# A change to a kernel

A Trainium2 kernel in raw Bass. Each change is traced through the code before it is run; then its result is given, and at the end why.

## The inputs

From the reference program:

~~~python
D_MODEL = 1024
BATCH = 1
SEQ = 512
DEPTH = 1
DEC_BATCH = 8
DEC_SEQ = 1
PAST_LEN = 1024
PAGE_SIZE = 128
LRU_WIDTH = D_MODEL // 2
LRU_BLOCKS = 8
LRU_BLOCK = LRU_WIDTH // LRU_BLOCKS
CONV_WIDTH = 4
LRU_C = 8.0
N_HEADS = 8
N_KV_HEADS = 2
HEAD_DIM = 64
Q_PER_KV = N_HEADS // N_KV_HEADS
ATTN_WIDTH = N_HEADS * HEAD_DIM
KV_WIDTH = N_KV_HEADS * HEAD_DIM
WINDOW = 128
BLOCK = 128
MIX_WIDTH = LRU_WIDTH + ATTN_WIDTH
IN_WIDTH = 2 * LRU_WIDTH + ATTN_WIDTH + 2 * KV_WIDTH
SPLITS = (LRU_WIDTH, 2 * LRU_WIDTH, 2 * LRU_WIDTH + ATTN_WIDTH, 2 * LRU_WIDTH + ATTN_WIDTH + KV_WIDTH)
N_GROUPS = 4
EXPERTS_PER_GROUP = 8
N_EXPERTS = N_GROUPS * EXPERTS_PER_GROUP
TOP_K = 2
D_EXPERT = D_MODEL // 4
DEEPNORM_ALPHA = (2.0 * DEPTH) ** 0.25
DEEPNORM_BETA = (8.0 * DEPTH) ** -0.25
LN_EPS = 1e-5
RMS_EPS = 1e-6
kernel_name = 'hymba_rglru_swa_sink_hier_moe_deepnorm_step'
~~~

The reference program's inputs, by name, type and shape:

~~~text
x_prompt: float32 [1, 512, 1024]
x_sample: float32 [8, 1, 1024]
c_prompt: float32 [1, 1024]
c_sample: float32 [8, 1024]
state_conv: float32 [1, 8, 3, 512]
state_h: float32 [1, 8, 512]
cache_k: float32 [1, 8, 128, 2, 64]
cache_v: float32 [1, 8, 128, 2, 64]
w_ada: float32 [1, 1024, 6144]
b_ada: float32 [1, 6144]
w_in: float32 [1, 1024, 1792]
conv_w: float32 [1, 4, 512]
conv_b: float32 [1, 512]
w_rg_a: float32 [1, 8, 64, 64]
b_rg_a: float32 [1, 8, 64]
w_rg_x: float32 [1, 8, 64, 64]
b_rg_x: float32 [1, 8, 64]
lru_lambda: float32 [1, 512]
sinks: float32 [1, 8]
g_lru: float32 [1, 512]
g_attn: float32 [1, 512]
w_out: float32 [1, 1024, 1024]
ln1_g: float32 [1, 1024]
ln1_b: float32 [1, 1024]
w_group: float32 [1, 1024, 4]
b_group: float32 [1, 4]
w_router: float32 [1, 4, 1024, 8]
b_router: float32 [1, 4, 8]
w_gate: float32 [1, 32, 1024, 256]
w_up: float32 [1, 32, 1024, 256]
w_down: float32 [1, 32, 256, 1024]
ln2_g: float32 [1, 1024]
ln2_b: float32 [1, 1024]
~~~

## The kernel

This version passes the check below. Parts that the changes do not touch are left out, as marked.

~~~python
import concourse.bass as bass
from concourse import mybir
from contextlib import ExitStack
F32 = mybir.dt.float32
BF16 = mybir.dt.bfloat16
I32 = mybir.dt.int32
U32 = mybir.dt.uint32
ALU = mybir.AluOpType
ACT = mybir.ActivationFunctionType
AX = mybir.AxisListType
P = 128
D = 1024
KD = D // P
T = 512
NS = 8
NT = T + NS
TT = T // P
HALF = 256
NC = NS + 1
W = 512
FW = W // P
INW = 1792
CW = 4
LB = 64
NH, NKV, HD = 8, 2, 64
G = NH // NKV
WIN = 128
NG, EPG, NE = 4, 8, 32
DE = 256
CAP = 64
NPAIR = NE // 2
MAXSTEP = (2 * NT + (CAP - 1) * NPAIR) // CAP
RING = 4
AHEAD = RING - 1
TURNS = (MAXSTEP + RING - 1) // RING
MINTURNS = NPAIR // RING
NSTEP = RING * TURNS + RING
ALPHA = 2.0 ** 0.25
LN_EPS = 1e-5
RMS_EPS = 1e-6
SCALE = HD ** -0.5
NEG = -1e30
NOWHERE = 1 << 20
CONV = T + CW - 1 + NS * CW
XC = CONV - (CW - 1)
S0 = T + CW - 1
XH = XC // 2
def build(nc, A, O):
    ctx = ExitStack()
    with ctx:
# ... lines 51 to 57 left out
        def place(name, shape, off, dt=F32):
            return nc.alloc_sbuf_tensor_at(name, shape, dt, offset=off)
        def row(name, shape, region, off, dt=F32):
            return place(name, shape, at[region] + off, dt)
        def small(name, shape, dt=F32):
            n = 1
            for s in shape[1:]:
                n *= s
            n *= 2 if dt == BF16 else 4
            t = place(name, shape, small_at[0], dt)
            small_at[0] += (n + 31) // 32 * 32
            assert small_at[0] <= nc.sbuf_usable_end, small_at
            return t
        late_at = [27648]
        def late(name, shape, dt=F32):
            n = 4
            for d in shape[1:]:
                n *= d
            t = row(name, shape, "w", late_at[0], dt)
            late_at[0] += (n + 31) // 32 * 32
            assert late_at[0] <= size["w"]
            return t
        x_tok = row("x_tok", [P, TT + 1, D], "x", 0)
        hT = row("hT", [P, KD, NT], "h", 0)
        yT = row("yT", [P, 2 * FW, NT], "y", 0)
        xb = row("xb", [P, 2, CONV], "w", 0)
        xc = row("xc", [P, 3, XC], "w", 4384)
# ... lines 85 to 93 left out
        X = row("X", [P, RING, D], "w", 0)
        XT = row("XT", [P, 2, KD, P], "w", 16384)
# ... lines 96 to 102 left out
        ps = row("ps", [P, 2, WIN + 1], "m", 12320)
        psT = row("psT", [P, 2, P], "m", 13376)
        qz = row("qz", [P, NS, 32], "m", 14400)
        pnd = row("pnd", [NS, 2, P], "m", 15424)
        pnm = row("pnm", [P, 2, NS], "m", 16448)
        knv = row("knv", [NS, 2, P], "m", 16512)
        klast = row("klast", [P, P], "m", 17536)
        tails = row("tails", [20, FW, P], "m", 18048)
        mod = row("mod", [P, 5, D], "m", 0)
        sq = row("sq", [P, 2 * FW, NT], "h", 0)
        smod = row("smod", [NS, 4, D], "h", 0)
        ada = row("ada", [P, 4, 2048], "r", 0)
        first = [ada[:, j, :] for j in range(4)] + [row(f"ada_w{j}", [P, 2048], "w", 8192 * j)[:, :] for j in range(2)] + [
            row(f"ada_m{j}", [P, 2048], "m", 8192 * j)[:, :] for j in range(2)]
        win = row("win", [P, 3, KD, 256], "r", 32768)
        crow = row("crow", [NC, D], "r", 57344)
        csil = row("csil", [NC, D], "r", 61440)
        fill = row("fill", [P, 2 * NSTEP], "r", 65536, I32)
        prm = row("prm", [40, P], "r", 66784)
# ... lines 122 to 126 left out
        mT = row("mT", [P, 2, KD, NC], "r", 97472)
        qT = row("qT", [P, FW, NT], "r", 71744)
        kTz = row("kTz", [P, NKV, 2, T], "r", 57344)
        vtok = row("vtok", [P, TT, P], "r", 65536)
        kvT = row("kvT", [P, 2, NT], "r", 67584)
        PT = row("PT", [P, 2, NKV, G * P], "r", 80064)
# ... lines 133 to 138 left out
        LGT = row("LGT", [NG + NE, NT], "r", 90112)
        rs = row("rs", [P, 264], "r", 96448)
        gb = row("gb", [P, D], "r", 67584)
        EXW = 2 * KD * DE + 2 * D
        GU = 2 * KD * DE
        SETS = 3
# ... lines 145 to 147 left out
        yout = row("yout", [P, 2, D], "w", 0)
        ident = small("ident", [P, P])
        mask = small("mask", [P, 2, P])
        tri = small("tri", [P, P], BF16)
        ones_bf = small("ones_bf", [P, P], BF16)
        ones = small("ones", [P, 32])
        iota_e = small("iota_e", [P, NE])
        iota_i = small("iota_i", [P, NE], I32)
        pair_id = small("pair_id", [P, TT + 1, 2, 2], I32)
        bsel = small("bsel", [P, 2, NS])
        par = small("par", [P, 40])
        stT = small("stT", [P, FW, 32])
        sp4 = small("sp4", [P, 2, FW])
        spt = small("spt", [P, 6, FW])
        tail_in = small("tail_in", [P, FW, 20])
        sinks8 = small("sinks8", [P, 2, NH])
        sink_s = small("sink_s", [P, 2])
        mx = small("mx", [P, 2, NH])
        nb = small("nb", [P, 2, NH])
        es = small("es", [P, 2, NH])
        sums = small("sums", [P, 2, NH])
# ... lines 169 to 191 left out
        LG = row("LG", [P, TT + 1, NG + NE], "y", 11776)
# ... lines 193 to 208 left out
        B = [ctx.enter_context(nc.psum_tensor(f"B{i}", [P, 512], F32)) for i in range(8)]
        m_dram = nc.dram_tensor("m_dram", (NC, 6, D), F32).ap()
        h_dram = nc.dram_tensor("h_dram", (NT, D), F32).ap()
        x1_dram = nc.dram_tensor("x1_dram", (NT, D), F32).ap()
        y_dram = nc.dram_tensor("y_dram", (2 * NT, D), F32).ap()
        table = nc.dram_tensor("table", (2 * NSTEP * CAP, 2), I32).ap()
        def sem(name):
            return ctx.enter_context(nc.semaphore(name))
# ... lines 217 to 237 left out
        snb_ready, sexp_done, sP_ready, sPT_ps, sPT_ready, sO_ps, sO_stored = (sem(n) for n in (
            "snb_ready", "sexp_done", "sP_ready", "sPT_ps", "sPT_ready", "sO_ps", "sO_stored"))
        S_ps, S_masked, nb_ready, exp_done, rden_ready, P_ready, Pv_ready = (sem(n) for n in (
            "S_ps", "S_masked", "nb_ready", "exp_done", "rden_ready", "P_ready", "Pv_ready"))
        PT_ps, PT_ready, O_ps, O_stored = (sem(n) for n in ("PT_ps", "PT_ready", "O_ps", "O_stored"))
        sq_ready, ss_sum_ps, ms_ready, rs_ready, rT_ready = (sem(n) for n in (
            "sq_ready", "ss_sum_ps", "ms_ready", "rs_ready", "rT_ready"))
        yg_ready, L_ps, A_ps, L_ready, A_used = (sem(n) for n in (
            "yg_ready", "L_ps", "A_ps", "L_ready", "A_used"))
# ... lines 247 to 264 left out
        ORDER = [0, 8, 1, 9, 2, 10, 3, 11, 12, 13, 4, 5, 6, 7]
        WCH = [0, 4, 1, 5, 6, 2, 3]
        GELU_AT, K_AT = 10, 8
        LAST = [max(q for q in range(len(ORDER)) if ORDER[q] // 2 == c) for c in WCH]
        HALVES = [(0, HALF), (HALF, NT - HALF)]
        TILES = [(t, P) for t in range(TT)] + [(TT, NS)]
        MIX = [(i, t, P if t < TT else NS) for i, t in enumerate([*range(TT - 1), TT, TT - 1])]
        block = ctx.enter_context(nc.Block())
        def pair_rows(ap):
            return ap.rearrange("(p k) n -> p k n", k=KD)
# ... lines 275 to 278 left out
        def _(sp):
# ... lines 280 to 301 left out
            def load_expert(e, p, q, parts=(True, True)):
                got = w_in[p % SETS]
                to = wex[p % SETS]
                if isinstance(e, int):
                    g, u_, d = (w[e].rearrange("p k f -> p (k f)") for w in (wg_d, wu_d, wd_d))
                else:
                    g, u_, d = (w[bass.ds(e, 1)].rearrange("a p k f -> p (a k f)") for w in (wg_d, wu_d, wd_d))
                if parts[0]:
                    sp.dma_start(to[:, q, 0:KD * DE], g).then_inc(got, 16)
                    sp.dma_start(to[:, q, KD * DE:GU], u_).then_inc(got, 16)
                if parts[1]:
                    sp.dma_start(to[:, q, GU:EXW], d).then_inc(down_in[p % SETS], 16)
            md = m_dram.rearrange("i a n -> i (a n)")
            def store_modulation(r, rows_):
                sp.wait_ge(m_ready, 2 * r)
                for g in range(4):
                    c0 = r * 2048 + g * 512
                    sp.dma_start(md[:, c0:c0 + 512], rows_[32 * g:32 * g + NC, :]).then_inc(m_stored, 16)
# ... lines 320 to 326 left out
            store_modulation(2, m_sb2)
            sp.wait_ge(sO_stored, 2)
            sp.wait_ge(state_done, 16 * 8)
            sp.wait_ge(cache_done, 16 * 3)
            sp.wait_ge(m_stored, 16 * 8)
            for n, i in enumerate((2, 4, 3)):
                sp.dma_start(mod[:, n, :], m_dram[NS:NC, i, :].broadcast_to((P, D))).then_inc(mod_in, 16)
            sp.dma_start(mod[:, 3, :], A["ln1_g"].broadcast_to((P, D))).then_inc(mod_in, 16)
            sp.dma_start(mod[:, 4, :], A["ln1_b"].broadcast_to((P, D))).then_inc(mod_in, 16)
            sp.wait_ge(ada_used, 24)
            sp.wait_ge(win_ps, 2 * len(ORDER))
            for q in range(2):
                load_expert(q, 0, q)
            sp.wait_ge(ss_sum_ps, 1)
            for n, i in enumerate((2, 4, 3)):
                sp.dma_start(smod[:, n, :], m_dram[0:NS, i, :]).then_inc(smod_in, 16)
            sp.wait_ge(O_stored, 2 * TT)
            sp.dma_start(wr[:, :, 0:NG], pair_rows(A["w_group"][0])).then_inc(wr_in, 16)
            for g in range(NG):
# ... lines 346 to 362 left out
            for n, a in ((3, "ln2_g"), (4, "ln2_b")):
                sp.dma_start(mod[:, n, :], A[a].broadcast_to((P, D))).then_inc(lnp_in, 16)
            sp.wait_ge(steps_ready, 1)
            def load_pair(i, j):
                last_step = sp.value_load(pend_i[0:1, bass.ds(SETS * i + (j - SETS), 1)], min_val=1, max_val=MAXSTEP)
                for half, done in enumerate((gu_ps, y_ps)):
                    sp.wait_ge(done, last_step)
                    for q in range(2):
                        load_expert(2 * SETS * i + (2 * j + q), j, q, (half == 0, half == 1))
# ... lines 372 to 377 left out
            sp.wait_ge(y_ps, last_step)
            sp.dma_start(mod[:, 0, :], m_dram[NS:NC, 5, :].broadcast_to((P, D))).then_inc(lnp_in, 16)
            sp.dma_start(smod[:, 3, :], m_dram[0:NS, 5, :]).then_inc(lnp_in, 16)
            sp.dma_start(x_tok[:, 0:TT, :], x1_dram[0:T, :].rearrange("(t p) d -> p t d", p=P)).then_inc(lnp_in, 16)
# ... lines 382 to 394 left out
        def _(pool):
            steps = [0]
            def link(ins):
                steps[0] += 1
                ins.then_inc(pool_step, 1)
                pool.wait_ge(pool_step, steps[0])
            def step(ins):
                steps[0] += 1
                ins.then_inc(pool_step, 1)
# ... lines 404 to 433 left out
            for j in range(4):
                pool.dma_start(b_row[32 * j:32 * j + NC, :, :],
                               A["b_ada"].rearrange("a (r j n) -> a r j n", r=3, j=4)[:, 0:2, j, :].broadcast_to((NC, 2, 512))).then_inc(brow_in, 16)
            wa = A["w_ada"][0].rearrange("(p k) n -> p k n", k=KD)
            for j in range(KD, 3 * KD - 4):
# ... lines 439 to 450 left out
            def late_bias_and_states():
                pool.wait_ge(win_ps, 2 * len(ORDER))
                link(pool.memset(b_row2[:, :], 0.0))
                for j in range(4):
                    pool.dma_start(b_row2[32 * j:32 * j + NC, :],
                                   A["b_ada"].rearrange("a (r j n) -> a r j n", r=3, j=4)[:, 2, j, :].broadcast_to((NC, 512))).then_inc(brow_in, 16)
                pool.wait_ge(vt_ready, 4)
                rows_ = tails[:, :, :].rearrange("r f p -> r (f p)")
# ... lines 459 to 499 left out
            def counted(*values):
                values = [v if isinstance(v, int) else pool.to_reg(v) for v in values]
                pool.wait_ge(tab_init, 16)
                return values if len(values) > 1 else values[0]
            def gather(j, s, n):
                pool.tensor_copy(gidx[:, j:j + 1], idx_all[:, bass.ds(s, 1), 0]).then_inc(idx_ready, 1)
                pool.wait_ge(idx_ready, counted(n + 1))
                pool.indirect_dma_start(X[:, j, :], None, h_dram[:, :],
                                        bass.IndirectOffsetOnAxis(ap=gidx[:, j:j + 1], axis=0),
                                        bounds_check=NT - 1, oob_is_err=False).then_inc(X_in[j], 16)
            def scatter(j, s):
                outputs = counted(s + 1)
                pool.wait_ge(y_v, outputs)
                pool.wait_ge(y_a, outputs)
                pool.tensor_copy(sidx[:, j:j + 1], idx_all[:, bass.ds(s, 1), 1]).then_inc(idx_ready, 1)
                pool.wait_ge(idx_ready, counted(AHEAD + 2 * s + 2))
                pool.indirect_dma_start(y_dram[:, :], bass.IndirectOffsetOnAxis(ap=sidx[:, j:j + 1], axis=0),
                                        yo[:, j, :], None, bounds_check=2 * NT - 1,
                                        oob_is_err=False).then_inc(y_out[j], 16)
            def turn(i, peeled):
                for j in range(RING):
                    s = RING * i + j
                    if not (peeled and j == 0):
                        pool.wait_ge(XT_ps, counted(2 * s))
                    gather((j + AHEAD) % RING, s + AHEAD, AHEAD + 2 * s)
                    scatter(j, s)
# ... lines 526 to 549 left out
        def _(act):
            steps = [0]
            def link(ins):
                steps[0] += 1
                ins.then_inc(act_step, 1)
                act.wait_ge(act_step, steps[0])
# ... lines 556 to 563 left out
            act.dma_start(stt_in[24:32, :], A["state_h"][0]).then_inc(small_in, 16)
            act.dma_start(sinks8[:, 0, :], A["sinks"].broadcast_to((P, NH))).then_inc(small_in, 16)
            act.wait_ge(consts, 1)
            for j in range(4):
# ... lines 568 to 593 left out
            def copy_cached_keys():
                for n in range(2):
                    act.wait_ge(kcT_ps, n + 1)
                    act.activation(kbT[:, 4 * n:4 * n + 4, 0:WIN], B[6 + n][:, :].rearrange("p (b w) -> p b w", w=WIN),
                                   ACT.Copy).then_inc(kcT_ready, 1)
            def sample_exponentials():
                act.wait_ge(snb_ready, 1)
                for n in range(2):
                    act.activation(sv[:, 3, n:n + 1], sink_s[:, 0:1], ACT.Exp, bias=sv[:, 2, n:n + 1]).then_inc(sexp_done, 1)
                for n in range(2):
                    act.activation(ps[:, n, :], ps[:, n, :], ACT.Exp, scale=SCALE, bias=sv[:, 2, n:n + 1],
                                   accum_out=sv[:, 4, n:n + 1]).then_inc(sexp_done, 1)
            for q, f in enumerate(ORDER):
                b0 = (q % 2) * 2
                if q < K_AT and q % 2 == 0:
                    act.wait_ge(win_ps, 2 * q + 1)
                    if f >= 2:
                        act.wait_ge(xc_ready, f - 1)
                    act.activation(xb[:, f % 2, CW - 1:CW - 1 + HALF], B[b0][:, 0:HALF], ACT.Copy).then_inc(zin_ready, 1)
                    act.wait_ge(win_ps, 2 * q + 2)
                    act.activation(xb[:, f % 2, CW - 1 + HALF:CW - 1 + T], B[b0 + 1][:, 0:T - HALF], ACT.Copy).then_inc(zin_ready, 1)
                    act.activation(xb[:, f % 2, S0 + CW - 1:CONV:CW], B[b0 + 1][:, T - HALF:NT - HALF], ACT.Copy).then_inc(zin_ready, 1)
                elif q < K_AT:
                    for h, (c0, cn) in enumerate(HALVES):
                        act.wait_ge(win_ps, 2 * q + h + 1)
                        act.activation(qT[:, f - 8, c0:c0 + cn], B[b0 + h][:, 0:cn], ACT.Copy).then_inc(q_ready, 1)
                elif q < GELU_AT:
                    if q == K_AT:
                        act.wait_ge(kz_zero, 2)
                        act.wait_ge(tab_init, 16)
                    for h, (c0, cn) in enumerate(HALVES):
                        act.wait_ge(win_ps, 2 * q + h + 1)
                        if q == K_AT:
                            cp = min(cn, T - c0)
                            for kv in range(NKV):
                                for half in range(2):
                                    act.activation(kTz[64 * half:64 * half + 64, kv, half, c0:c0 + cp],
                                                   B[b0 + h][64 * kv:64 * kv + 64, 0:cp], ACT.Copy)
                        act.activation(kvT[:, q - K_AT, c0:c0 + cn], B[b0 + h][:, 0:cn], ACT.Copy).then_inc(kv_ready, 1)
                else:
# ... lines 634 to 645 left out
            for f in range(FW):
                act.activation(sq[:, f, :], yT[:, f, :], ACT.Square).then_inc(sq_ready, 1)
            def exps(b):
                keys = slice(0, 2 * P) if b else slice(P, 2 * P)
                act.wait_ge(nb_ready, 2 * (b + 1))
                act.activation(es[:, b % 2, :], es[:, b % 2, :], ACT.Exp).then_inc(exp_done, 1)
                for h in range(NH):
                    act.activation(Pm[b % 3][:, h, keys], Pm[b % 3][:, h, keys], ACT.Exp, scale=SCALE,
                                   bias=nb[:, b % 2, h:h + 1], accum_out=sums[:, b % 2, h:h + 1]).then_inc(exp_done, 1)
            def pt_count(b):
                return 0 if b == 0 else 2 + 4 * (b - 1)
            def evacuate_PT(b):
                first = pt_count(b)
                kbs = (0, 1) if b else (1,)
                for n, (kb, kv) in enumerate((kb, kv) for kv in range(NKV) for kb in kbs):
                    act.wait_ge(PT_ps, first + n + 1)
                    if b and n == 0:
                        act.wait_ge(O_ps, b)
                    act.activation(PT[:, kb, kv, :], B[4 + n % 2][:, :], ACT.Copy).then_inc(PT_ready, 1)
            for b in range(TT + 1):
                if b < TT:
                    exps(b)
                if b >= 1:
                    evacuate_PT(b - 1)
            act.wait_ge(sO_stored, 2)
            act.wait_ge(O_stored, 2 * TT)
            for f in range(FW, 2 * FW):
                act.activation(sq[:, f, :], yT[:, f, :], ACT.Square).then_inc(sq_ready, 1)
            act.wait_ge(ms_ready, 1)
            act.activation(rs[:, :], rs[:, :], ACT.Sqrt).then_inc(rs_ready, 1)
            def mixer_out(i, t, n):
                act.wait_ge(L_ps, i + 1)
                if i >= 2:
                    act.wait_ge(h2_ready, i - 1)
                for c in range(2):
                    src = B[c][:, :] if t < TT else B[7][32 * c:32 * c + n, :]
                    act.activation(u[0:n, i % 2, c * 512:(c + 1) * 512], src, ACT.Copy, scale=rT[0:n, t, 0:1]).then_inc(L_ready, 1)
            def xhat(i, t, n):
                act.wait_ge(var_ready, i + 1)
                act.activation(st1[0:n, 1:2], st1[0:n, 0:1], ACT.Sqrt).then_inc(std_ready, 1)
                act.wait_ge(norm_ready, i + 1)
                act.activation(x_tok[0:n, t, :], u[0:n, i % 2, :], ACT.Identity, scale=st1[0:n, 2:3],
                               bias=st1[0:n, 3:4]).then_inc(xhat_ready, 1)
            def copy_h2T(i, t, n):
                act.wait_ge(h2T_ps, 2 * i + 2)
                act.activation(h2T[:, 4:8, t * P:t * P + n], B[5][:, :].rearrange("p (k m) -> p k m", m=P)[:, :, 0:n], ACT.Copy).then_inc(h2T_a, 1)
# ... lines 692 to 703 left out
            def copy_XT(s, n):
                act.wait_ge(XT_ps, 2 * n + 2)
                act.activation(XT[:, s % 2, 4:8, :], B[1][:, :].rearrange("p (k m) -> p k m", m=P), ACT.Copy).then_inc(XT_a, 1)
            def turn(i, peeled):
                for j in range(RING):
                    n = RING * i + j
                    act.wait_ge(gu_ps, n + 1)
                    act.activation(silu_g[:, :], B[2 + j % 2][:, 0:DE], ACT.Silu).then_inc(silu_done, 1)
                    act.wait_ge(zT_ps, n + 1)
                    act.activation(zT[:, :, :], B[4][:, 0:2 * P].rearrange("p (k m) -> p k m", m=P), ACT.Copy).then_inc(zT_ready, 1)
                    copy_XT(j + 1, n + 1)
                    act.wait_ge(y_ps, n + 1)
                    if not peeled:
                        act.wait_ge(y_out[j], 16 * i)
                    act.activation(yo[:, j, 512:D], B[6][:, :], ACT.Copy).then_inc(y_a, 1)
# ... lines 719 to 726 left out
            def xhat2(t, n):
                act.wait_ge(var_ready, TT + 2 + t)
                act.activation(st1[0:n, 1:2], st1[0:n, 0:1], ACT.Sqrt).then_inc(std_ready, 1)
                act.wait_ge(norm_ready, TT + 2 + t)
                act.activation(yy[0:n, t, 0, :], yy[0:n, t, 0, :], ACT.Identity, scale=st1[0:n, 2:3],
                               bias=st1[0:n, 3:4]).then_inc(xhat_ready, 1)
# ... lines 733 to 735 left out
        def _(dve):
            steps = [0]
            def link(ins):
                steps[0] += 1
                ins.then_inc(dve_step, 1)
                dve.wait_ge(dve_step, steps[0])
            def step(ins):
                steps[0] += 1
                ins.then_inc(dve_step, 1)
            def settle():
                dve.wait_ge(dve_step, steps[0])
            dve.wait_ge(cT_ps, 1)
# ... lines 748 to 754 left out
            dve.wait_ge(small_ps, 1)
            dve.tensor_copy(par[:, :], B[5][:, 0:40]).then_inc(small_ready, 1)
            dve.tensor_copy(stT[:, :, :], B[5][:, 64:64 + FW * 32].rearrange("p (f c) -> p f c", c=32)).then_inc(small_ready, 1)
            dve.wait_ge(small_ready, 2)
# ... lines 759 to 780 left out
            def modulation(r):
                dve.wait_ge(ada_used, KD * (r + 1))
                if r != 1:
                    dve.wait_ge(brow_in, 16 * (4 if r == 0 else 8))
                bank, bias, to = (B[7], b_row2, m_sb2) if r == 2 else (B[4], b_row[:, r, :], m_sb[:, r, :])
                link(dve.tensor_tensor(to[:, :], bank[:, :], bias[:, :], ALU.add))
                plus = {0: (64, 128), 1: (0, 64), 2: (0, 128)}[r]
                for p0 in range(plus[0], plus[1], 64):
                    dve.tensor_scalar(to[p0:p0 + 64, :], to[p0:p0 + 64, :], 1.0, None, ALU.add).then_inc(m_ready, 1)
# ... lines 790 to 826 left out
            def lru(f):
# ... lines 828 to 838 left out
                link(dve.tensor_tensor(yT[:, f, T:NT], yT[:, f, T:NT], ti[:, S0:XC:CW], ALU.add))
                dve.tensor_copy(tail_in[:, f, 11:20], yT[:, f, T - 1:NT]).then_inc(lru_done, 1)
            conv(0)
            for f in range(1, FW):
# ... lines 843 to 846 left out
            def times_gate(f):
                dve.wait_ge(gelu_ready, 2 * (f + 1))
                dve.tensor_tensor(yT[:, f, :], yT[:, f, :], gel[:, f, :], ALU.mult).then_inc(ylru, 1)
            dve.wait_ge(vt_ps, 1)
            dve.tensor_copy(vtok[:, :, :], B[5][:, :].rearrange("p (t d) -> p t d", d=P)).then_inc(vt_ready, 1)
# ... lines 852 to 856 left out
            dve.wait_ge(q_ready, 2 * FW)
            for kv in range(NKV):
                for half in range(2):
                    dve.tensor_copy(qz[64 * kv:64 * kv + 64, :, kv * G + half:(kv + 1) * G:2].rearrange("p b i -> p i b"),
                                    qT[64 * half:64 * half + 64, 2 * kv:2 * kv + 2, T:NT]).then_inc(qz_ready, 1)
            dve.wait_ge(kv_ready, 2)
            dve.tensor_copy(kbT[:, :, WIN:WIN + 1], kvT[:, 0, T:NT].rearrange("p (b a) -> p b a", a=1)).then_inc(qz_ready, 1)
# ... lines 864 to 895 left out
            def denominators(b):
                dve.wait_ge(exp_done, (NH + 1) * (b + 1))
                if b >= 2:
                    dve.wait_ge(P_ready, G * (b - 1))
                link(dve.tensor_tensor(sums[:, b % 2, :], sums[:, b % 2, :], es[:, b % 2, :], ALU.add))
                dve.reciprocal(rden[:, b % 2, :], sums[:, b % 2, :]).then_inc(rden_ready, 1)
                dve.wait_ge(rden_ready, b + 1)
                keys = slice(0, 2 * P) if b else slice(P, 2 * P)
                for h in range(G):
                    dve.tensor_scalar(Pm[b % 3][:, h, keys], Pm[b % 3][:, h, keys], rden[:, b % 2, h:h + 1], None,
                                      ALU.mult).then_inc(Pv_ready, 1)
            def store_O(b):
                dve.wait_ge(O_ps, b + 1)
                for kv in range(NKV):
                    for half in range(2):
                        i = dve.tensor_copy(yT[64 * half:64 * half + 64, FW + 2 * kv:FW + 2 * kv + 2, b * P:(b + 1) * P],
                                            B[6][64 * kv:64 * kv + 64, :].rearrange("p (g q) -> p g q", q=P)[:, half::2, :])
                        if half:
                            i.then_inc(O_stored, 1)
                        else:
                            step(i)
            for b in range(TT + 2):
                if b < TT:
                    mask_rows(b)
                if b == 0:
                    dve.wait_ge(sPT_ps, 1)
                    dve.tensor_copy(psT[:, :, :], B[6][:, 0:2 * P].rearrange("p (n m) -> p n m", m=P)).then_inc(sPT_ready, 1)
                    dve.tensor_copy(pnd[:, :, :], B[7][0:NS, 0:2 * P].rearrange("p (n m) -> p n m", m=P)).then_inc(sPT_ready, 1)
                if 1 <= b <= TT:
                    denominators(b - 1)
                if b == 1:
                    dve.wait_ge(sO_ps, 1)
                    for kv in range(NKV):
                        for half in range(2):
                            i = dve.tensor_copy(yT[64 * half:64 * half + 64, FW + 2 * kv:FW + 2 * kv + 2, T:NT].rearrange("p i b -> p b i"),
                                                B[5][64 * kv:64 * kv + 64, 0:NS * 32].rearrange("p (b h) -> p b h", h=32)[:, :, kv * G + half:(kv + 1) * G:2])
                            if half:
                                i.then_inc(sO_stored, 1)
                            else:
                                step(i)
                if b == 2:
                    dve.wait_ge(sq_ready, FW)
                    for f in range(FW):
                        dve.tensor_scalar(yT[:, f, :], yT[:, f, :], par[:, 32 + f:33 + f], None, ALU.mult).then_inc(yg_ready, 1)
                if b >= 2:
                    store_O(b - 2)
                if b == 3:
                    modulation(2)
            dve.wait_ge(ss_sum_ps, 1)
            dve.tensor_scalar(rs[:, :], B[4][:, 0:264], 1.0 / W, RMS_EPS, ALU.mult, ALU.add).then_inc(ms_ready, 1)
            for f in range(FW, 2 * FW):
                dve.tensor_scalar(yT[:, f, :], yT[:, f, :], par[:, 32 + f:33 + f], None, ALU.mult).then_inc(yg_ready, 1)
            dve.wait_ge(rs_ready, 1)
            dve.reciprocal(rs[:, :], rs[:, :]).then_inc(rs_ready, 1)
            dve.wait_ge(ss_sum_ps, 2)
            for c in range(2):
                dve.tensor_copy(rT[:, 0:TT, :].rearrange("p (h c) g -> p h c g", c=2)[:, :, c, :],
                                B[5][:, c * P:(c + 1) * P].rearrange("p (g h x) -> p h g x", g=2, h=2)[:, :, :, 0]).then_inc(rT_ready, 1)
            dve.tensor_copy(rT[0:NS, TT, :], B[5][0:NS, 2 * P:3 * P].rearrange("p (g h x) -> p g h x", g=2, h=2)[:, :, 1, 0]).then_inc(rT_ready, 1)
            dve.wait_ge(rT_ready, 3)
            dve.wait_ge(mod_in, 16 * 5)
            def layer_norm_stats(src, n, i):
                for c in range(2):
                    step(dve.bn_stats(bn[0:n, c, :], src[:, c * 512:(c + 1) * 512]))
                settle()
                link(dve.bn_aggr(mv[0:n, :], bn[0:n, :, :].rearrange("p a b -> p (a b)")))
                dve.tensor_scalar(st1[0:n, 0:1], mv[0:n, 1:2], LN_EPS, None, ALU.add).then_inc(var_ready, 1)
                dve.wait_ge(std_ready, i + 1)
                link(dve.reciprocal(st1[0:n, 2:3], st1[0:n, 1:2]))
                dve.scalar_tensor_tensor(out=st1[0:n, 3:4], in0=mv[0:n, 0:1], scalar=-1.0, in1=st1[0:n, 2:3],
                                         op0=ALU.mult, op1=ALU.mult).then_inc(norm_ready, 1)
            def copy_h2T(i, t, n):
                dve.wait_ge(h2T_ps, 2 * i + 1)
                dve.tensor_copy(h2T[:, 0:4, t * P:t * P + n], B[4][:, :].rearrange("p (k m) -> p k m", m=P)[:, :, 0:n]).then_inc(h2T_v, 1)
# ... lines 970 to 984 left out
            def modulate2(i, t, n):
                scale = mod[:, 1, :] if t < TT else smod[0:NS, 1, :]
                shift = mod[:, 2, :] if t < TT else smod[0:NS, 2, :]
                if i >= 2:
                    dve.wait_ge(h2_stored[i % 2], 16 * (i // 2))
                    dve.wait_ge(h2T_ps, 2 * (i - 1))
                link(dve.scalar_tensor_tensor(out=h2[0:n, i % 2, :], in0=u[0:n, i % 2, :], scalar=mv[0:n, 0:1], in1=scale,
                                              op0=ALU.subtract, op1=ALU.mult))
                dve.scalar_tensor_tensor(out=h2[0:n, i % 2, :], in0=h2[0:n, i % 2, :], scalar=st1[0:n, 2:3], in1=shift,
                                         op0=ALU.mult, op1=ALU.add).then_inc(h2_ready, 1)
            def first_output(i, t, n):
                dve.wait_ge(xhat_ready, i + 1)
                link(dve.tensor_tensor(x_tok[0:n, t, :], x_tok[0:n, t, :], mod[0:n, 3, :], ALU.mult))
                dve.tensor_tensor(x_tok[0:n, t, :], x_tok[0:n, t, :], mod[0:n, 4, :], ALU.add).then_inc(x1_ready, 1)
# ... lines 999 to 1016 left out
            def per_tile(v, n):
                return v.rearrange("p (t a) -> p t a", a=1).broadcast_to((P, TT + 1, n))
            def numbers(n):
                return iota_e[:, 0:n].rearrange("p (a n) -> p a n", a=1).broadcast_to((P, TT + 1, n))
            def first_of(value, best, n, out):
                e_, c_ = eq[:, :, 0:n], cand[:, :, 0:n]
                link(dve.tensor_tensor(e_, value, per_tile(best, n), ALU.is_equal))
                link(dve.scalar_tensor_tensor(out=c_, in0=e_, scalar=-1024.0, in1=numbers(n), op0=ALU.mult, op1=ALU.add))
                link(dve.tensor_reduce(col[:, 6, :], c_, AX.X, ALU.min))
                link(dve.tensor_tensor(out, c_, per_tile(col[:, 6, :], n), ALU.is_equal))
# ... lines 1027 to 1089 left out
            def copy_XT(s, n):
                dve.wait_ge(XT_ps, 2 * n + 1)
                dve.tensor_copy(XT[:, s % 2, 0:4, :], B[0][:, :].rearrange("p (k m) -> p k m", m=P)).then_inc(XT_v, 1)
            def turn(i, peeled):
                for j in range(RING):
                    n = RING * i + j
                    dve.wait_ge(silu_done, n + 1)
                    if not (peeled and j == 0):
                        dve.wait_ge(zT_ps, n)
                    dve.tensor_tensor(z[:, :], silu_g[:, :], B[2 + j % 2][:, DE:2 * DE], ALU.mult).then_inc(z_ready, 1)
                    copy_XT(j + 1, n + 1)
                    dve.wait_ge(y_ps, n + 1)
                    if not peeled:
                        dve.wait_ge(y_out[j], 16 * i)
                    dve.tensor_copy(yo[:, j, 0:512], B[5][:, :]).then_inc(y_v, 1)
# ... lines 1105 to 1112 left out
            for t, n in TILES:
                for c in range(2):
                    dve.tensor_scalar(wdiag[0:n, t, c, 0:n], ident[0:n, 0:n], wt[0:n, t, c:c + 1], None, ALU.mult).then_inc(wdiag_ready, 1)
            dve.wait_ge(lnp_in, 96)
            for t, n in TILES:
# ... lines 1118 to 1131 left out
        def _(pe):
# ... lines 1133 to 1137 left out
            def modulation(chunks):
                for j in chunks:
                    r, k = j // KD, j % KD
                    if r == 1 and k == 0:
                        pe.wait_ge(m_ready, r)
                    if j >= 3 * KD - 4:
                        pe.wait_ge(ada_in[j % 4], 32)
                    elif r:
                        pe.wait_ge(ada2_in[j % 4], 16 * ((j - KD) // 4 + 1))
                    else:
                        pe.wait_ge(ada_in[j] if j < 4 else yy_in[j - 4], 16)
                    w = ada[:, j % 4, :] if r else first[j]
                    for g in range(4):
                        last = pe.matmul(B[7 if r == 2 else 4][32 * g:32 * g + 32, :], cT[:, k, :], w[:, g * 512:(g + 1) * 512],
                                         start=(k == 0), stop=(k == KD - 1))
                    last.then_inc(ada_used, 1)
# ... lines 1154 to 1182 left out
            def evacuated(q):
                if q < K_AT and q % 2 == 0:
                    pe.wait_ge(zin_ready, 3 * (q // 2 + 1))
                elif q < K_AT:
                    pe.wait_ge(q_ready, 2 * (q // 2 + 1))
                elif q < GELU_AT:
                    pe.wait_ge(kv_ready, 2 * (q - K_AT + 1))
                else:
                    pe.wait_ge(gelu_ready, 2 * (q - GELU_AT + 1))
# ... lines 1192 to 1209 left out
            def lru_gate(f, g):
                pe.wait_ge(xc_ready, f + 1)
                if f == 0:
                    pe.wait_ge(wrg_in, 16 * 4)
                    pe.wait_ge(mT_ready, 4)
                for h in range(2):
                    if 2 * f + g:
                        pe.wait_ge(gate_tanh, 4 * f + 2 * (g - 1) + h + 1)
                    pe.matmul(B[6 + h][:, 0:XH], wrg[:, g, f, :], xc[:, f % 3, h * XH:(h + 1) * XH],
                              start=True, stop=True).then_inc(gate_ps, 1)
# ... lines 1220 to 1232 left out
            def cached_keys():
                pe.wait_ge(vt_ready, 4)
                pe.wait_ge(kv_in, 16 * 4)
                for b in range(NS):
                    last = pe.transpose(B[6 + b // 4][:, (b % 4) * P:(b % 4 + 1) * P], kc[:, b, :], ident[:, :])
                    if b % 4 == 3:
                        last.then_inc(kcT_ps, 1)
            def sample_scores():
                pe.wait_ge(kcT_ready, 2)
                pe.wait_ge(qz_ready, 5)
                for b in range(NS):
                    j = b % 4
                    c0 = (b // 4) * (WIN + 1)
                    last = pe.matmul(B[5][32 * j:32 * j + 32, c0:c0 + WIN + 1], qz[:, b, :], kbT[:, b, :], start=True, stop=True)
                last.then_inc(ss_ps, 1)
# ... lines 1248 to 1259 left out
            def scores(b):
                k0 = max(0, b - 1) * P
                kn = (b + 1) * P - k0
                for p in range(NH // 2):
                    if b:
                        pe.wait_ge(S_masked, NH * (b - 1) + 2 * p + 2)
                    pe.matmul(B[p][:, 0:2 * kn], qT[:, p, b * P:(b + 1) * P], kTz[:, p // 2, :, k0:k0 + kn],
                              start=True, stop=True).then_inc(S_ps, 1)
            def pt_count(b):
                return 0 if b == 0 else 2 + 4 * (b - 1)
            def weigh(b):
                first = pt_count(b)
                kbs = (0, 1) if b else (1,)
                n = 0
                for kv in range(NKV):
                    pe.wait_ge(P_ready if kv else Pv_ready, G * (b + 1))
                    for kb in kbs:
                        if first + n >= 2:
                            pe.wait_ge(PT_ready, first + n - 1)
                        for g in range(G):
                            last = pe.transpose(B[4 + n % 2][:, g * P:(g + 1) * P],
                                                Pm[b % 3][:, kv * G + g, kb * P:(kb + 1) * P], ident[:, :])
                        last.then_inc(PT_ps, 1)
                        n += 1
                if b:
                    pe.wait_ge(O_stored, 2 * b)
                pe.wait_ge(PT_ready, first + n)
                for kb in kbs:
                    for kv in range(NKV):
                        last = pe.matmul(B[6][64 * kv:64 * kv + 64, :], vtok[:, b - 1 + kb, 64 * kv:64 * kv + 64],
                                         PT[:, kb, kv, :], start=(kb == kbs[0]), stop=(kb == 1))
                last.then_inc(O_ps, 1)
            evacuated(GELU_AT + 2)
            evacuated(GELU_AT + 3)
            scores(0)
            pe.wait_ge(sP_ready, 2)
            for n in range(2):
                pe.transpose(B[6][:, n * P:(n + 1) * P], ps[:, n, 0:WIN], ident[:, :])
            for n in range(2):
                last = pe.transpose(B[7][0:NS, n * P:(n + 1) * P], pnm[:, n, :], ident[:, :])
            last.then_inc(sPT_ps, 1)
            scores(1)
            pe.wait_ge(sPT_ready, 2)
            for b in range(NS):
                pe.matmul(B[5][:, 32 * b:32 * b + 32], knv[:, 1, :], pnd[:, b // 4, 32 * (b % 4):32 * (b % 4) + 32], start=True, stop=False)
                last = pe.matmul(B[5][:, 32 * b:32 * b + 32], vc[:, b, :], psT[:, b // 4, 32 * (b % 4):32 * (b % 4) + 32],
                                 start=False, stop=True)
            last.then_inc(sO_ps, 1)
            pe.wait_ge(m_ready, 2)
            pe.wait_ge(sO_stored, 2)
            for b in range(TT):
                if b < 3:
                    modulation(range(2 * KD + (0, 4, 6)[b], 2 * KD + (4, 6, 8)[b]))
                if b + 2 < TT:
                    scores(b + 2)
                weigh(b)
            def first_lru_part(c):
                for f in range(FW):
                    last = pe.matmul(B[c][:, :], yT[:, f, 0:P], wout[:, f, c * 512:(c + 1) * 512], start=(f == 0), stop=(f == FW - 1))
                if c:
                    last.then_inc(L_ps, 1)
            pe.wait_ge(S_masked, NH * TT)
            pe.wait_ge(yg_ready, FW)
            pe.wait_ge(wout_in, 16)
            first_lru_part(0)
            pe.wait_ge(PT_ready, pt_count(TT))
            for f in range(FW):
                for g in range(2):
                    pe.wait_ge(sq_ready, 4 * g + f + 1 if g == 0 else 2 * FW)
                    for h in range(2):
                        j = 2 * g + h
                        last = pe.matmul(B[4][32 * j:32 * j + 32, 0:264], ones[:, :], sq[:, 4 * g + f, h * HALF:h * HALF + 264],
                                         start=(f == 0), stop=(f == FW - 1))
            last.then_inc(ss_sum_ps, 1)
            first_lru_part(1)
            pe.wait_ge(rs_ready, 2)
            for c in range(2):
                pe.transpose(B[5][:, c * P:(c + 1) * P], rs[:, c * P:(c + 1) * P], ident[:, :])
            pe.transpose(B[5][0:NS, 2 * P:3 * P], rs[:, 2 * P:2 * P + NS], ident[:, :]).then_inc(ss_sum_ps, 1)
            def project_out(i, t, n, groups=(0, 1)):
                if t == 0:
                    pe.wait_ge(yg_ready, 2 * FW)
                if t < TT:
                    for g in groups:
                        if i:
                            pe.wait_ge(A_used if g else L_ready, 2 * (i if i < TT else i - 1))
                        for f in range(FW):
                            for c in range(2):
                                last = pe.matmul(B[2 * g + c][:, :], yT[:, FW * g + f, t * P:(t + 1) * P],
                                                 wout[:, FW * g + f, c * 512:(c + 1) * 512], start=(f == 0), stop=(f == FW - 1))
                        last.then_inc(A_ps if g else L_ps, 1)
                else:
                    pe.wait_ge(m_ready, 4)
                    for f in range(FW):
                        for g in range(2):
                            for c in range(2):
                                j = 2 * g + c
                                last = pe.matmul(B[7][32 * j:32 * j + n, :], yT[:, FW * g + f, T:NT],
                                                 wout[:, FW * g + f, c * 512:(c + 1) * 512], start=(f == 0), stop=(f == FW - 1))
                    last.then_inc(L_ps, 1)
            def transpose_h2(i, t, n):
                pe.wait_ge(h2_ready, i + 1)
                if i == 0:
                    pe.wait_ge(rT_ready, 3)
                else:
                    pe.wait_ge(h2T_v, i)
                    pe.wait_ge(h2T_a, i)
                for k in range(KD):
                    last = pe.transpose(B[4 + k // 4][:, (k % 4) * P:(k % 4) * P + n], h2[0:n, i % 2, k::KD], ident[0:n, 0:n])
                    if k % 4 == 3:
                        last.then_inc(h2T_ps, 1)
            def logits(bank, c0, cn):
                for k in range(KD):
                    last = pe.matmul(B[bank][0:NG + NE, 0:cn], wr[:, k, :], h2T[:, k, c0:c0 + cn], start=(k == 0), stop=(k == KD - 1))
                last.then_inc(lgT_ps, 1)
            project_out(*MIX[0], groups=(1,))
            for i in range(1, TT):
                project_out(*MIX[i])
                if i < TT - 1:
                    transpose_h2(*MIX[i - 1])
            project_out(*MIX[TT], groups=(0,))
            transpose_h2(*MIX[TT - 2])
            project_out(*MIX[TT], groups=(1,))
            transpose_h2(*MIX[TT - 1])
            pe.wait_ge(wr_in, 16 * 5)
# ... lines 1385 to 1390 left out
            for t, n in TILES:
                last = pe.transpose(B[6][0:n, t * (NG + NE):(t + 1) * (NG + NE)], LGT[:, t * P:t * P + n], ident[0:NG + NE, 0:NG + NE])
            last.then_inc(lg_ps, 1)
            pe.wait_ge(hot_ready, 1)
# ... lines 1395 to 1401 left out
            last.then_inc(rank_ps, 1)
            def transpose_X(j, i, half):
                for k in range(4 * half, 4 * half + 4):
                    last = pe.transpose(B[half][:, (k % 4) * P:(k % 4 + 1) * P], X[:, j, k::KD], ident[:, :])
                last.then_inc(XT_ps, 1)
            def turn(i, peeled):
                for j in range(RING):
# ... lines 1409 to 1412 left out
                    for pl in range(SETS):
                        with pe.If(place == pl):
# ... lines 1415 to 1426 left out
                            for k in range(2):
                                last = pe.transpose(B[4][:, k * P:(k + 1) * P], z[:, k::2], ident[:, :])
                            last.then_inc(zT_ps, 1)
                            transpose_X((j + 1) % RING, i, 1)
# ... lines 1431 to 1463 left out
_INS = ["x_prompt", "x_sample", "c_prompt", "c_sample", "state_conv", "state_h", "cache_k", "cache_v", "w_ada", "b_ada",
# ... lines 1465 to 1467 left out
_OUTS = [(1, T, D), (NS, 1, D), (1, 1, CW - 1, W), (1, 1, W), (1, 1, WIN, NKV, HD), (1, 1, WIN, NKV, HD),
         (1, NS, CW - 1, W), (1, NS, W), (1, NS, WIN, NKV, HD), (1, NS, WIN, NKV, HD)]
def kernel(**inputs):
# ... lines 1471 to 1475 left out
    for name in _INS:
        a = np.ascontiguousarray(inputs[name])
        arrays[f"in_{name}"] = a
        A[name] = nc.dram_tensor(f"in_{name}", a.shape, mybir.dt.from_np(a.dtype), kind="ExternalInput").ap()
    for i, shape in enumerate(_OUTS):
        O.append(nc.dram_tensor(f"out_{i}", shape, F32, kind="ExternalOutput").ap())
# ... lines 1482 to 1485 left out
~~~

## The check

Each version is built for the chip and then run in the instruction-level simulator with its race detector on. The run must end, and the outputs must be finite and agree with the reference within bounds. A version can fail by a data race, a semaphore race, a deadlock, NaN or inf, wrong values, a read of memory that it has not written, or a refusal by the build. The simulator fills memory that was never written with NaN and refuses most reads of bytes that still belong to an earlier tile.

## Change 1, to the kernel above

~~~diff
--- before.py
+++ after.py
@@ -109,7 +109,7 @@
         klast = row("klast", [P, P], "m", 17536)
         tails = row("tails", [20, FW, P], "m", 18048)
         mod = row("mod", [P, 5, D], "m", 0)
-        sq = row("sq", [P, 2 * FW, NT], "h", 0)
+        sq = row("sq", [P, FW, NT], "h", 0)
         smod = row("smod", [NS, 4, D], "h", 0)
         ada = row("ada", [P, 4, 2048], "r", 0)
         first = [ada[:, j, :] for j in range(4)] + [row(f"ada_w{j}", [P, 2048], "w", 8192 * j)[:, :] for j in range(2)] + [
@@ -156,6 +156,7 @@
         pair_id = small("pair_id", [P, TT + 1, 2, 2], I32)
         bsel = small("bsel", [P, 2, NS])
         par = small("par", [P, 40])
+        gA = small("gA", [P, G])
         stT = small("stT", [P, FW, 32])
         sp4 = small("sp4", [P, 2, FW])
         spt = small("spt", [P, 6, FW])
@@ -662,15 +663,17 @@
                     if b and n == 0:
                         act.wait_ge(O_ps, b)
                     act.activation(PT[:, kb, kv, :], B[4 + n % 2][:, :], ACT.Copy).then_inc(PT_ready, 1)
+            def squares(b):
+                act.wait_ge(O_ps, b + 1)
+                act.activation(qT[:, :, b * P:(b + 1) * P], B[6][:, :].rearrange("p (g q) -> p g q", q=P), ACT.Square).then_inc(sq_ready, 1)
             for b in range(TT + 1):
                 if b < TT:
                     exps(b)
+                if b >= 2:
+                    squares(b - 2)
                 if b >= 1:
                     evacuate_PT(b - 1)
-            act.wait_ge(sO_stored, 2)
-            act.wait_ge(O_stored, 2 * TT)
-            for f in range(FW, 2 * FW):
-                act.activation(sq[:, f, :], yT[:, f, :], ACT.Square).then_inc(sq_ready, 1)
+            squares(TT - 1)
             act.wait_ge(ms_ready, 1)
             act.activation(rs[:, :], rs[:, :], ACT.Sqrt).then_inc(rs_ready, 1)
             def mixer_out(i, t, n):
@@ -908,8 +911,9 @@
                 dve.wait_ge(O_ps, b + 1)
                 for kv in range(NKV):
                     for half in range(2):
-                        i = dve.tensor_copy(yT[64 * half:64 * half + 64, FW + 2 * kv:FW + 2 * kv + 2, b * P:(b + 1) * P],
-                                            B[6][64 * kv:64 * kv + 64, :].rearrange("p (g q) -> p g q", q=P)[:, half::2, :])
+                        i = dve.tensor_tensor(yT[64 * half:64 * half + 64, FW + 2 * kv:FW + 2 * kv + 2, b * P:(b + 1) * P],
+                                              B[6][64 * kv:64 * kv + 64, :].rearrange("p (g q) -> p g q", q=P)[:, half::2, :],
+                                              gA[64 * kv:64 * kv + 64, half::2].rearrange("p (g q) -> p g q", q=1).broadcast_to((HD, 2, P)), ALU.mult)
                         if half:
                             i.then_inc(O_stored, 1)
                         else:
@@ -924,15 +928,26 @@
                 if 1 <= b <= TT:
                     denominators(b - 1)
                 if b == 1:
+                    for kv in range(NKV):
+                        for half in range(2):
+                            step(dve.tensor_copy(gA[HD * kv:HD * kv + HD, half::2],
+                                                 par[HD * half:HD * half + HD, 32 + FW + 2 * kv:32 + FW + 2 * kv + 2]))
+                    settle()
                     dve.wait_ge(sO_ps, 1)
                     for kv in range(NKV):
                         for half in range(2):
-                            i = dve.tensor_copy(yT[64 * half:64 * half + 64, FW + 2 * kv:FW + 2 * kv + 2, T:NT].rearrange("p i b -> p b i"),
-                                                B[5][64 * kv:64 * kv + 64, 0:NS * 32].rearrange("p (b h) -> p b h", h=32)[:, :, kv * G + half:(kv + 1) * G:2])
+                            heads = B[5][64 * kv:64 * kv + 64, 0:NS * 32].rearrange("p (b h) -> p b h", h=32)[:, :, kv * G + half:(kv + 1) * G:2]
+                            i = dve.tensor_tensor(yT[64 * half:64 * half + 64, FW + 2 * kv:FW + 2 * kv + 2, T:NT].rearrange("p i b -> p b i"), heads,
+                                                  gA[64 * kv:64 * kv + 64, half::2].rearrange("p (b g) -> p b g", b=1).broadcast_to((HD, NS, 2)), ALU.mult)
                             if half:
                                 i.then_inc(sO_stored, 1)
                             else:
                                 step(i)
+                    for kv in range(NKV):
+                        heads = B[5][64 * kv:64 * kv + 64, 0:NS * 32].rearrange("p (b h) -> p b h", h=32)[:, :, kv * G:(kv + 1) * G]
+                        dve.tensor_copy(qT[64 * kv:64 * kv + 64, :, T:NT].rearrange("p g b -> p b g"), heads).then_inc(sO_stored, 1)
+                    dve.wait_ge(sO_stored, 4)
+                    link(dve.tensor_tensor(qT[:, :, T:NT], qT[:, :, T:NT], qT[:, :, T:NT], ALU.mult))
                 if b == 2:
                     dve.wait_ge(sq_ready, FW)
                     for f in range(FW):
@@ -943,8 +958,6 @@
                     modulation(2)
             dve.wait_ge(ss_sum_ps, 1)
             dve.tensor_scalar(rs[:, :], B[4][:, 0:264], 1.0 / W, RMS_EPS, ALU.mult, ALU.add).then_inc(ms_ready, 1)
-            for f in range(FW, 2 * FW):
-                dve.tensor_scalar(yT[:, f, :], yT[:, f, :], par[:, 32 + f:33 + f], None, ALU.mult).then_inc(yg_ready, 1)
             dve.wait_ge(rs_ready, 1)
             dve.reciprocal(rs[:, :], rs[:, :]).then_inc(rs_ready, 1)
             dve.wait_ge(ss_sum_ps, 2)
@@ -1283,6 +1296,7 @@
                         n += 1
                 if b:
                     pe.wait_ge(O_stored, 2 * b)
+                    pe.wait_ge(sq_ready, FW + b)
                 pe.wait_ge(PT_ready, first + n)
                 for kb in kbs:
                     for kv in range(NKV):
@@ -1306,7 +1320,7 @@
                                  start=False, stop=True)
             last.then_inc(sO_ps, 1)
             pe.wait_ge(m_ready, 2)
-            pe.wait_ge(sO_stored, 2)
+            pe.wait_ge(sO_stored, 4)
             for b in range(TT):
                 if b < 3:
                     modulation(range(2 * KD + (0, 4, 6)[b], 2 * KD + (4, 6, 8)[b]))
@@ -1325,20 +1339,18 @@
             pe.wait_ge(PT_ready, pt_count(TT))
             for f in range(FW):
                 for g in range(2):
-                    pe.wait_ge(sq_ready, 4 * g + f + 1 if g == 0 else 2 * FW)
+                    pe.wait_ge(sq_ready, f + 1 if g == 0 else FW + TT)
+                    if g:
+                        pe.wait_ge(O_stored, 2 * TT)
                     for h in range(2):
                         j = 2 * g + h
-                        last = pe.matmul(B[4][32 * j:32 * j + 32, 0:264], ones[:, :], sq[:, 4 * g + f, h * HALF:h * HALF + 264],
+                        last = pe.matmul(B[4][32 * j:32 * j + 32, 0:264], ones[:, :], (sq, qT)[g][:, f, h * HALF:h * HALF + 264],
                                          start=(f == 0), stop=(f == FW - 1))
             last.then_inc(ss_sum_ps, 1)
             first_lru_part(1)
-            pe.wait_ge(rs_ready, 2)
-            for c in range(2):
-                pe.transpose(B[5][:, c * P:(c + 1) * P], rs[:, c * P:(c + 1) * P], ident[:, :])
-            pe.transpose(B[5][0:NS, 2 * P:3 * P], rs[:, 2 * P:2 * P + NS], ident[:, :]).then_inc(ss_sum_ps, 1)
             def project_out(i, t, n, groups=(0, 1)):
                 if t == 0:
-                    pe.wait_ge(yg_ready, 2 * FW)
+                    pe.wait_ge(O_stored, 2 * TT)
                 if t < TT:
                     for g in groups:
                         if i:
@@ -1372,6 +1384,10 @@
                 for k in range(KD):
                     last = pe.matmul(B[bank][0:NG + NE, 0:cn], wr[:, k, :], h2T[:, k, c0:c0 + cn], start=(k == 0), stop=(k == KD - 1))
                 last.then_inc(lgT_ps, 1)
+            pe.wait_ge(rs_ready, 2)
+            for c in range(2):
+                pe.transpose(B[5][:, c * P:(c + 1) * P], rs[:, c * P:(c + 1) * P], ident[:, :])
+            pe.transpose(B[5][0:NS, 2 * P:3 * P], rs[:, 2 * P:2 * P + NS], ident[:, :]).then_inc(ss_sum_ps, 1)
             project_out(*MIX[0], groups=(1,))
             for i in range(1, TT):
                 project_out(*MIX[i])
~~~

### Trace

1. The hunks, in order.
- `sq` shrinks from 2*FW to FW planes, region "h".
- New small tile `gA` [P, 4].
- ACT: `squares(b)` reads B[6], writes `qT` block b, increments `sq_ready`. The old attention squares go, with their waits on `sO_stored` 2 and `O_stored` 8.
- DVE `store_O`: a multiply by `gA` replaces the copy out of B[6].
- DVE at b == 1: fills `gA`; sample heads from B[5] are multiplied into `yT`, copied to `qT[:, :, T:NT]` and squared there; `sO_stored` now reaches 4.
- DVE: the late gain multiply and its four `yg_ready` increments go.
- PE: `weigh` also waits `sq_ready` FW+b; `sO_stored` 4; the sums read `(sq, qT)[g]`; `project_out` waits `O_stored` 8; the `rs` transposes move below the function definitions.

2. Does `gA` hold the right gain? Output head kv*4+2i+half sits in `yT` plane FW+2kv+i, partitions 64*half. The fill copies `par[64*half.., 36+2kv : 38+2kv]` to `gA[64*kv.., half::2]`, so gA[64kv+d, 2i+half] is column 36+2kv+i, the column of the removed multiply for that plane. `settle()` follows the four `step` copies and precedes both uses. `par` was written before `dve.wait_ge(small_ready, 2)`. The gain is right.

3. Operand legality. In `store_O`, in0 is [64, 2, 128] in PSUM and in1 is [64, 2, 1] broadcast to (64, 2, 128) in SBUF. The sample form is [64, 8, 2] against a (64, 8, 2) broadcast. Each has one PSUM input and one SBUF input, both starting at 64*kv; the Trainium skill's VectorE page ties the hang to two SBUF inputs in different quadrants, which does not arise here. The in-place square has both inputs on partition 0. `gA` costs 32 bytes of small space; that total cannot be formed from the printed lines.

4. Is the squared sum unchanged? `squares(b)` takes B[6] as [128, 4, 128], each row 64*kv+d and each g once, into all four `qT` planes. The ones-matmul sums all partitions and planes, so the different placement of heads is harmless, and the value is taken before the gain. The sample copies cover kv 0 and 1 with four heads each. Slices 0:264 and 256:520 lie inside NT = 520. The LRU half still squares ungained `yT`: DVE waits `sq_ready` FW before its gain.

5. Does a `qT` write hit a live read? `scores(b)` reads block b. `squares(b)` waits `O_ps` b+1, produced by `weigh(b)`, which follows `scores(b)` on PE, and the Trainium skill's TensorE page has matmuls complete in program order. For b = 0, `scores(2)` may still run but reads only block 2 of `qT`. For columns T:NT, the earlier readers are the `qz` copies; `sO_ps` comes after `sample_scores`, which waits `qz_ready` 5. No conflict.

6. Is the sample square visible to PE? `sO_stored` 4 is reached before the in-place multiply, so that wait alone does not cover it. The multiply is a `link`, so every later `store_O` increment follows its completion, and PE waits `O_stored` 2*TT = 8 before reading `qT`. That wait closes it.

7. Counts. `sq_ready`: 4 from the LRU planes, then squares(0..3) give 5..8, all from ACT. `weigh(1)` waits 5, `weigh(3)` waits 7, the sums wait 8. `O_stored`: two per block, 8 in all. `sO_stored`: kv 0 and 1 at half 1 give 2, the copies 4. SP's wait of 2 still follows `sO_ps`, so the sample tiles in "m" are finished with. The printed `yg_ready` wait is FW, still supplied.

8. Can the new waits cycle? ACT runs exps(0); exps(1), evac(0); exps(2), squares(0), evac(1); exps(3), squares(1), evac(2); squares(2), evac(3); squares(3). squares(0) needs `weigh(0)`, fed by evac(0), already issued. `weigh(1)` needs squares(0) and evac(1), both before squares(1). `weigh(3)` needs squares(2) and evac(3), both before squares(3). DVE supplies `store_O(0)` at b = 2 without needing squares(0). PE's `sO_stored` 4 needs `sO_ps`, issued earlier. No cycle is visible, with `mask_rows` partly left out.

9. Write-after-read on B[5] and B[6]. B[5] is next overwritten by the transposes of `weigh(0)`, behind `sO_stored` 4. B[6] is rewritten by `weigh(b)` only after `O_stored` 2b and `sq_ready` FW+b, so both readers are done. The last `squares(3)` is waited for before the sums. These close.

10. Are the two readers of B[6] ordered against each other? ACT: `act.wait_ge(O_ps, b + 1)`, then a read of `B[6][:, :]` on all 128 partitions. DVE: `dve.wait_ge(O_ps, b + 1)`, then reads of `B[6][64 * kv:64 * kv + 64, :]`. For b = 0 both are released by `O_ps` = 1; for b = 3 both by 4. ACT does not wait on `O_stored`, and the only DVE wait on `sq_ready` is FW = 4, met by the LRU squares before squares(0). For the last block ACT has evac(3) behind it and DVE has denominators(3) behind it, so both stand ready at `O_ps` 4. The Trainium skill's PSUM page says ScalarE and VectorE on one bank and quadrant at once raise `PSUM_COLLISION`, reads against reads included, and that colliding readers mostly get wrong data. The removed ACT block read `yT` in SBUF after `O_stored` 8, so ACT formerly had no such access to B[6]. Nothing printed closes this.

11. Remaining places. The `rs` transposes keep their program place, after `first_lru_part(1)` and before the first `project_out`. `project_out` group 1 reads gained `yT` behind `O_stored` 8. Whether a left-out tile overlays `qT` during its longer life cannot be settled: such placements, `wr`'s among them, are unseen, though `wr`'s load also waits for `ss_sum_ps` 1, behind the sums.

12. Weighing: counts, values and progress hold. The unclosed place is step 10, met first around squares(0) against `store_O(0)` and most plainly at block 3. It is a pair of reads, so a detector that flags only pairs with a write would let it through; that keeps a pass quite possible. As the lines stand, the forecast is an unordered ACT/DVE access to bank B[6], a PSUM bank conflict.

Verdict before the run: it fails with a data race (chance of passing: 46 in 100).

### Result

The version failed with a data race.

~~~text
PsumBankConflict: PSUM bank conflict (core 0): Activation READ(B6) and the earlier DVE READ(B6) both use PSUM bank 6, partitions 0-31, and nothing orders them: the earlier instruction is DVE instruction #232 and engine Activation is only synchronized with DVE instructions through #220.
Prior Instruction I-1970 : DVE TensorTensor out=[dt.float32@yT_51_set+268320:[[4160, 64], [520, 2], [1, 128]]] in=[dt.float32@B6_set+128:[[512, 64], [256, 2], [1, 128]], dt.float32@gA_130_set+1:[[4, 64], [2, 2], [0, 128]]] op=AluOpType.mult  update:S[O_stored]++1
Current Instruction I-1296 : ACT Activation wait:S[O_ps]>=1 out=[dt.float32@qT_99_set:[[2080, 128], [520, 4], [1, 128]]] in=[dt.float32@B6_set:[[512, 128], [1, 512]], 0, 1, 0] func=ActivationFunctionType.Square  update:S[sq_ready]++1
~~~

## Trying a fix

Step 10 found this: at b = 0 `squares(0)` (ACT, `O_ps` >= 1) reads B6 while DVE #232, the gain multiply in `store_O(0)`, reads it. Activation's knowledge of DVE ends at #220. The repair must order both readers; `O_stored` 2 * (b + 1) marks each `store_O(b)` complete.

~~~diff
--- before.py
+++ after.py
@@ -666,4 +666,5 @@
             def squares(b):
                 act.wait_ge(O_ps, b + 1)
+                act.wait_ge(O_stored, 2 * (b + 1))
                 act.activation(qT[:, :, b * P:(b + 1) * P], B[6][:, :].rearrange("p (g q) -> p g q", q=P), ACT.Square).then_inc(sq_ready, 1)
             for b in range(TT + 1):
~~~

Each square now follows all four DVE reads of its block, and `sq_ready` still holds PE back from rewriting B6. No count or space changes. `store_O(b)` needs only PT copies that ACT issues before `squares(b)`, so no new cycle appears in the printed lines. The remaining risk is a second fault hidden by the first, such as a left-out tile laid over `qT`; that is less likely than a pass. Chance of passing: 85 in 100.

The patched version passed the check.

The pass confirms that the added wait orders the two readers of `B[6]`; the patched version was not run on a chip. The patch cures the fault. It gives up the overlap of ACT's square with DVE's multiplies, and what ACT issues after `squares(b)`, such as `evacuate_PT(b + 1)`, now also stands behind `store_O(b)`. The forecast's "`store_O(b)` needs only PT copies" is false: it also needs `exps(b + 1)` or earlier through DVE's `denominators` and, for b above 0, `squares(b - 1)`. ACT issues all of these first.

## Why change 1 failed

The rule that decides the case is the one on the Trainium skill's PSUM page: two engines on one bank and quadrant need an order, reads against reads included. Before the change, DVE's copy was the only reader of each block's result in `B[6]`, so its wait on PE was enough.

Results on a chip could be wrong where the reads overlap: that page reports that colliding readers mostly get wrong data.

The trace in hindsight. The forecast was right, and step 10 decided it. Step 12's doubt, that a detector "that flags only pairs with a write would let it through", is settled: this one flags READ against READ.

One sentence of step 5 is false: `scores(2)` stands before `weigh(0)` in PE's loop, so at `O_ps` 1 it is already complete. The one that may still run is `scores(3)`, which reads only block 3 of `qT`, so the step's conclusion holds. Step 8 rested partly on left-out `mask_rows`, and step 11 left `wr`'s placement against `qT` open; the patched version leaves those lines alone, so its pass clears both for the simulator.

To carry over. When a change gives a second engine its own read of a PSUM bank, check that a wait orders it against the first engine's read of the same bank and quadrant; both waiting on the producer's semaphore leaves them unordered, and two reads can collide.
